# A change to a kernel

A Trainium2 kernel in Tile. Each change is traced through the code before it is run; then its result is given, and at the end why.

## The inputs

From the reference program:

~~~python
D_MODEL = 1024
BATCH = 1
SEQ = 1024
DEPTH = 1
GRID_W = 64
CTX_LEN = 256
S5_WIDTH = 512
S5_GROUP_CH = 16
S5_GROUPS = S5_WIDTH // S5_GROUP_CH
S5_STATE = 64
DT_MIN = 1e-3
DT_MAX = 1e-1
CONV_WIDTH = 512
CONV_K = 3
N_EXPERT_GROUPS = 4
EXPERTS_PER_GROUP = 8
N_EXPERTS = N_EXPERT_GROUPS * EXPERTS_PER_GROUP
EXPERT_FF = 512
TOP_K_IN_GROUP = 2
EXPERT_BLOCK = 128
IN_PROJ_WIDTH = S5_WIDTH + 3 * CONV_WIDTH + 2 * D_MODEL
ALPHA = (2.0 * DEPTH) ** 0.25
BETA = (8.0 * DEPTH) ** -0.25
LN_EPS = 1e-6
POS_BASE = 10000.0
kernel_name = 'hybrid_s5_shortconv_hmoe_prefix_block'
~~~

The reference program's inputs, by name, type and shape:

~~~text
x: float32 [1, 1024, 1024]
c: float32 [1, 1024]
ctx: float32 [1, 256, 1024]
c_ctx: float32 [1024]
w_ada: float32 [1, 1024, 6144]
b_ada: float32 [1, 6144]
w_in: float32 [1, 1024, 4096]
s5_log_dt_f: float32 [1, 32]
s5_a_re_f: float32 [1, 32, 64]
s5_a_im_f: float32 [1, 32, 64]
s5_b_re_f: float32 [1, 32, 64, 16]
s5_b_im_f: float32 [1, 32, 64, 16]
s5_c_re_f: float32 [1, 32, 16, 64]
s5_c_im_f: float32 [1, 32, 16, 64]
s5_log_dt_b: float32 [1, 32]
s5_a_re_b: float32 [1, 32, 64]
s5_a_im_b: float32 [1, 32, 64]
s5_b_re_b: float32 [1, 32, 64, 16]
s5_b_im_b: float32 [1, 32, 64, 16]
s5_c_re_b: float32 [1, 32, 16, 64]
s5_c_im_b: float32 [1, 32, 16, 64]
s5_d: float32 [1, 32, 16]
s5_w_glu_val: float32 [1, 512, 1024]
s5_w_glu_gate: float32 [1, 512, 1024]
conv_w: float32 [1, 3, 512]
conv_w_out: float32 [1, 512, 1024]
w_o: float32 [1, 1024, 1024]
ln1_g: float32 [1, 1024]
ln1_b: float32 [1, 1024]
router_w_group: float32 [1, 1024, 4]
router_b_group: float32 [1, 4]
router_w_expert: float32 [1, 1024, 32]
router_b_expert: float32 [1, 32]
exp_w_gate: float32 [1, 32, 1024, 512]
exp_w_up: float32 [1, 32, 1024, 512]
exp_w_down: float32 [1, 32, 512, 1024]
ln2_g: float32 [1, 1024]
ln2_b: float32 [1, 1024]
~~~

## The kernel

This version passes the check below. Parts that the changes do not touch are left out, as marked.

~~~python
import math
from itertools import count
from contextlib import ExitStack
import concourse.bass as bass
import concourse.tile as tile
from concourse import mybir
from concourse.masks import make_identity
from concourse._compat import with_exitstack
F32 = mybir.dt.float32
F32R = mybir.dt.float32r
BF16 = mybir.dt.bfloat16
I32 = mybir.dt.int32
AF = mybir.ActivationFunctionType
ALU = mybir.AluOpType
AX = mybir.AxisListType
PSUM = bass.MemoryType.PSUM
DRAM = bass.MemoryType.DRAM
P = 128
T = 1024
D = 1024
NT = T // P
NK = D // P
NE = 32
FF = 512
NPAIR = 16
CH = 8
NJ = T // CH
NJC = 32
ALPHA = 2.0 ** 0.25
EPS = 1e-6
SLOTS = 128
NB = 8
BIG = 128.0
HUGE = 1e30
MAGIC = 12582912.0
# ... lines 36 to 43 left out
def block_kernel(ctx: ExitStack, tc: tile.TileContext, I, out):
    nc = tc.nc
    V, S, G, PE = nc.vector, nc.scalar, nc.gpsimd, nc.tensor
    def pool(stack, name, bufs=1, **kw):
        return stack.enter_context(tc.tile_pool(name=name, bufs=bufs, reuse_waits="tile", **kw))
    const = pool(ctx, "const")
    scratch = pool(ctx, "scratch", space=DRAM)
    ld = nc.sync.dma_start
    def dram(name, shape, dtype=F32):
        return scratch.tile(shape, dtype, tag=name, name=name)
    def sb(pl, name, shape, dtype=F32, **kw):
        return pl.tile(shape, dtype, tag=kw.pop("tag", name), name=name, **kw)
# ... lines 56 to 75 left out
    S.activation(sc, sc, AF.Silu)
    def split(hi, lo, src, eng=None):
        S.activation(hi, src, AF.Copy)
        (eng or V).tensor_tensor(lo, src, hi.bitcast(F32), op=ALU.subtract)
    def mm3(ps, a, b, first, last):
        PE.matmul(ps, a[0], b[0], start=first, stop=False)
        PE.matmul(ps, a[0], b[1], start=False, stop=False)
        PE.matmul(ps, a[1], b[0], start=False, stop=last)
    def ln_stats(pl, src):
        st = sb(pl, "st", [P, 2, 6])
        V.bn_stats(st[:, 0, :], src[:, 0:512])
        V.bn_stats(st[:, 1, :], src[:, 512:1024])
        mv = sb(pl, "mv", [P, 2])
        V.bn_aggr(mv, st)
        ve = sb(pl, "ve", [P, 1])
        V.tensor_scalar(ve, mv[:, 1:2], EPS, None, op0=ALU.add)
        rs = sb(pl, "rs", [P, 1])
        G.tensor_tensor(rs, ve, neghalf, op=ALU.pow)
        return mv[:, 0:1], rs
# ... lines 95 to 113 left out
    MARK = object()
    def prep_small(sp, sa, sbm):
        sh = [P, 2, NPAIR]
        def t(name):
            return sb(sp, name, sh, bufs=1)
        are, aim = sa[:, 0:2, :], sa[:, 2:4, :]
# ... lines 120 to 149 left out
        V.tensor_scalar(kk, th, INV2PI, MAGIC, op0=ALU.mult, op1=ALU.add)
        yield
        V.tensor_scalar(kk, kk, MAGIC, None, op0=ALU.subtract)
# ... lines 153 to 156 left out
        V.tensor_scalar(th, th, 0.5, None, op0=ALU.mult)
# ... lines 158 to 170 left out
        V.scalar_tensor_tensor(t1, sn, 1.0, th, op0=ALU.add, op1=ALU.mult)
        yield
        V.tensor_scalar(cs, cs, 1.0, None, op0=ALU.add)
        yield
        V.scalar_tensor_tensor(sn, t1, 2.0, cs, op0=ALU.mult, op1=ALU.mult)
# ... lines 176 to 234 left out
        def bro(ap):
            return ap.unsqueeze(3).to_broadcast([P, 2, NPAIR, 16])
# ... lines 237 to 250 left out
    GN, DN = 6, 4
    RW, XT, XN, MR = {}, {}, {}, {}
    SEQ = [0, 1, ("c", 0), ("c", 1), 2, 3, 4, 5, 6, 7]
    def load_x(x):
        if x < len(SEQ):
            k = SEQ[x]
            XT[x] = sb(lp, "xt", [P, D], bufs=4)
            ld(XT[x], I["x"][k] if type(k) is int else I["ctx"][k[1]])
    def load_g(g):
        RW["g", g] = sb(rawp, "raw", [P, 2, NK, P], bufs=GN)
        ld(RW["g", g], I["w_ada"][2 * g:2 * g + 2].rearrange("n p k c -> p n k c"))
    def load_d(d):
        RW["d", d] = sb(rawp, "rawd", [P, NK, P], bufs=DN)
        ld(RW["d", d], I["w_ada"][2 * GN + d])
    def load_u(i):
        RW["u", i] = sb(ep, "raw", [P, 2, 512], bufs=2)
        ld(RW["u", i], I["w_u"][i])
    mt_ps = sb(ps1, "mt", [P, 16, 2])
    ROW = {}
    def ada_pe(g):
        w = RW.pop(("g", g))
        pr = sb(ps1, "pu", [P, 512], bufs=2)
        for k in range(NK):
            PE.matmul(pr[0:2, 0:256], sc[:, k, :], w[:, :, k, :], start=(k == 0), stop=(k == NK - 1))
        ROW[g] = sb(rawp, "row", [2, 256], bufs=3)
        S.activation(ROW[g], pr[0:2, 0:256], AF.Copy)
        if g:
            ada_tp(g - 1)
    def ada_tp(g):
        for z in range(2):
            PE.transpose(mt_ps[:, 2 * g + z, :], ROW[g][:, z * P:(z + 1) * P], ident[0:2, 0:2])
    def ada_dve(d):
        w = RW.pop(("d", d))
        acc = sb(rawp, "acc", [P, 2, P], bufs=DN)
        for k in range(NK):
            for v in range(2):
                if k == 0:
                    V.tensor_scalar(acc[:, v], w[:, 0, :], sc[:, 0, v:v + 1], None, op0=ALU.mult)
                else:
                    V.scalar_tensor_tensor(acc[:, v], w[:, k, :], sc[:, k, v:v + 1], acc[:, v], op0=ALU.mult, op1=ALU.add)
                yield
        ACC.append(acc)
    def ada_sum(d):
        for v in range(2):
            PE.matmul(mt_ps[:, 2 * GN + d, v:v + 1], ACC[d][:, v], ones, start=True, stop=True)
    ACC = []
    PP = {}
    def pos_pe(x):
        if x < len(SEQ) and type(SEQ[x]) is int:
            PP[x] = sb(ps1, "pp", [P, 512])
            PE.matmul(PP[x], sel[:, SEQ[x], :], cemb, start=True, stop=True)
    def pos_pool(x):
        if x < len(SEQ) and type(SEQ[x]) is int:
            G.tensor_tensor(XT[x][:, 0:512], XT[x][:, 0:512], posr, op=ALU.add)
    def ln_a(x):
        if x >= len(SEQ):
            return
        xt = XT[x]
        if x in PP:
            V.tensor_add(xt[:, 512:1024], xt[:, 512:1024], PP.pop(x))
            ld(xs_d[SEQ[x]], xt)
        MR[x] = ln_stats(lp, xt)
    def ln_n(x):
        if x < len(SEQ):
            XN[x] = sb(lp, "xn", [P, D], bufs=3)
            V.tensor_scalar(XN[x], XT.pop(x), *MR.pop(x), op0=ALU.subtract, op1=ALU.mult)
    TM = {}
    def ln_t(x):
# ... lines 319 to 323 left out
        for q in range(2):
# ... lines 325 to 328 left out
            for z in range(4):
                c = 4 * q + z
                S.activation(TM[x, q][:, z, :], pt[:, z, :], AF.Identity,
                             scale=modT[:, 8 + c, which:which + 1], bias=modT[:, c, which:which + 1])
    def ln_h(x, q, eng):
        if x >= len(SEQ):
            return
        k = SEQ[x]
        off = k * P if type(k) is int else CO + k[1] * P
        tm = TM.pop((x, q))
        a, b = hh[:, 4 * q:4 * q + 4, off:off + P], hl[:, 4 * q:4 * q + 4, off:off + P]
        V.tensor_copy(a, tm)
        eng.tensor_tensor(b, tm, a.bitcast(F32), op=ALU.subtract)
    wuh = sb(wup, "wuh", [P, NK, 512], F32R)
    wul = sb(wup, "wul", [P, NK, 512], F32R)
    def split_u(i, eng):
        split(wuh[:, 2 * i:2 * i + 2], wul[:, 2 * i:2 * i + 2], RW.pop(("u", i)), eng)
    def gemm_x(i):
        pu = sb(ps1, "pu", [P, 512], bufs=2)
        for k in range(NK):
            mm3(pu, (hh[:, k, i * P:(i + 1) * P], hl[:, k, i * P:(i + 1) * P]), (wuh[:, k, :], wul[:, k, :]), k == 0, k == NK - 1)
        S.activation(uj[:, :, i, :], pu.rearrange("p (g c) -> p g c", c=16), AF.Copy)
    UT, UC = {}, {}
    def ctx_gemm(m):
        pu = sb(ps1, "pu", [P, 512], bufs=2)
        for k in range(NK):
            mm3(pu[:, 0:256], (wuh[:, k, m * P:(m + 1) * P], wul[:, k, m * P:(m + 1) * P]),
                (hh[:, k, CO:T], hl[:, k, CO:T]), k == 0, k == NK - 1)
        UT[m] = sb(lp, "ut", [P, 256])
        S.activation(UT[m], pu[:, 0:256], AF.Copy)
    def ctx_t1(m):
        UC[m] = sb(ep, "ucj", [NJC, 8, CH, 16], bufs=2)
        for q in range(2):
            pt = sb(ps1, "tp", [P, 4, P], bufs=3)
            for z in range(4):
                s_ = 4 * q + z
                PE.transpose(pt[0:NJC, z, :], UT[m][:, s_ * NJC:(s_ + 1) * NJC], ident)
            V.tensor_copy(UC[m][:, :, 4 * q:4 * q + 4, :].rearrange("p g s c -> p s g c"),
                          pt[0:NJC].rearrange("p s (g c) -> p s g c", c=16))
    def ctx_t2(m):
        pt = sb(ps1, "tp", [P, 512], bufs=3)
        for z in range(8):
            PE.transpose(pt[:, z * NJC:(z + 1) * NJC], UC[m][:, z].rearrange("p s c -> p (s c)"), ident[0:NJC, 0:NJC])
        split(uch[:, 8 * m:8 * m + 8], ucl[:, 8 * m:8 * m + 8], pt[:, 0:256].rearrange("p (a b) -> p a b", a=8))
    UNITS = [("m", 0), ("m", 1), ("m", 2)]
# ... lines 374 to 376 left out
    COL = {"z": 0, "b": 4, "c": 8, "m": 12}
    UW, WS = {}, {}
    def load_unit(i):
        if i < len(UNITS):
            UW[i] = sb(rawq, "raw", [P, NK, P])
            ld(UW[i], I["w_r"][COL[UNITS[i][0]] + UNITS[i][1]])
    def split_unit(i):
        if i < len(UNITS):
            WS[i] = sb(wq, "wh", [P, NK, P], F32R), sb(wq, "wl", [P, NK, P], F32R)
            split(*WS[i], UW.pop(i), G)
    CO = T - 2 * P
    small = prep_small(lp, sa, sbm)
    def chain(*gens):
        for g in gens:
            yield from g
    def weave2(*gens):
        live = list(gens)
        while live:
            for g in list(live):
                if next(g, live) is live:
                    live.remove(g)
# ... lines 398 to 418 left out
    def take(g, n):
        for _ in range(n):
            if next(g, MARK) is MARK:
                return
            yield
# ... lines 424 to 451 left out
    hl = sb(hp, "hl", [P, NK, T], F32R)
# ... lines 453 to 484 left out
        for _ in take(small, 1 if x < 7 else 18 if x == 7 else 3):
# ... lines 486 to 501 left out
    def half_mm(i, n):
        pg = sb(psg, f"g{n}", [P, 512])
        wh, wl = WS[i]
        for k in range(NK):
            mm3(pg, (wh[:, k, :], wl[:, k, :]), (hh[:, k, n * 512:(n + 1) * 512], hl[:, k, n * 512:(n + 1) * 512]),
                k == 0, k == NK - 1)
        if n:
            del WS[i]
        return pg
    CV = {}
    def post(i, n, pg):
# ... lines 513 to 522 left out
        elif kind == "c":
            v = CV[m][0]
            V.tensor_mul(v[:, c], pg, v[:, c])
            if n:
# ... lines 527 to 530 left out
                L = T - P
                def edge(t_, t0):
                    return t_[:, t0 * P:(t0 + 1) * P].rearrange("p (r j) -> p r j", j=8)
                a0, a7, v0, v7 = edge(ac, 0), edge(ac, 7), edge(v, 0), edge(v, 7)
# ... lines 535 to 542 left out
    DF = []
    def later(dst, src):
        DF.append((dst, src))
    def flush():
        for dst, src in DF:
            ld(dst, src)
        DF.clear()
    def half(before=(), after=()):
# ... lines 551 to 573 left out
    QN = 4
# ... lines 575 to 578 left out
    cvp = pool(pp, "cvp")
    def cmul(eng, n, q, tab, d, lo, a, b, c_, d_, op_re, op_im):
        sl = slice(QN * q, QN * q + QN)
        def pw(r):
            return tab[:, d, r, sl, lo:lo + CH].unsqueeze(3).to_broadcast(full)
        def mt(ap):
            return ap[:, sl].unsqueeze(2).to_broadcast(full)
        re, im = (sb(sp, f"c{n}{z}", full, bufs=2 - n) for z in "ri")
        x, y = (sb(sp, f"c{n}{z}", full) for z in "xy")
        eng.tensor_tensor(re, pw(0), mt(a), op=ALU.mult)
        eng.tensor_tensor(x, pw(1), mt(b), op=ALU.mult)
        eng.tensor_tensor(im, pw(0), mt(c_), op=ALU.mult)
        eng.tensor_tensor(y, pw(1), mt(d_), op=ALU.mult)
        eng.tensor_tensor(re, re, x, op=op_re)
        eng.tensor_tensor(im, im, y, op=op_im)
        return re, im
    def prep_v(q, d):
        tab, lo = (pd, 1) if d == 0 else (pa, 0)
# ... lines 597 to 617 left out
        rr = []
# ... lines 619 to 638 left out
            rh, rl = (sb(sk, f"r{x}", [P, QN, 2, P], F32R) for x in "hl")
# ... lines 640 to 645 left out
        kh, kl = (sb(sk, f"k{x}", [32, QN, 272], F32R) for x in "hl")
# ... lines 647 to 649 left out
    def prep_m(q):
        for s in range(CH):
            ld(w_d[q][:, :, s * 16:(s + 1) * 16, 256:384].rearrange("n g c x -> (n g) c x"),
               k_d[q].rearrange("n q (h c) x -> (n q h) c x", h=2)[:, :, (8 - s) * 16:(16 - s) * 16])
        yield
    AR = {}
    def ada_to(raw, pl):
        AR["raw"], AR["pl"] = raw, pl
    BR = {}
    def ada_rest(q):
        w = sb(*AR["raw"], [P, NK, P])
# ... lines 661 to 663 left out
            BR[0] = sb(AR["pl"], "br", [1, 2 * P])
            ld(BR[0], I["b_ada"][0:1, 2048 + q * P:2048 + (q + 2) * P])
        acc = sb(AR["pl"], "acc", [P, P])
# ... lines 667 to 671 left out
            BR[1] = sb(AR["pl"], "mr", [1, 2 * P])
# ... lines 673 to 680 left out
    AQ = []
    def ada_start():
        g_ = next(aq, None)
        if g_ is not None:
            AQ.append(g_)
            next(g_)
    def ada_slot(more):
        if AC:
            next(AC.pop(0), None)
        if AQ:
            AC.append(AQ.pop(0))
            next(AC[0])
        if more:
            ada_start()
    AC = []
    ada_to((rawq, "raw"), acp)
    HP = 20
    before, after = [[] for _ in range(HP + 8)], [[] for _ in range(HP + 8)]
# ... lines 699 to 724 left out
    WT, UP, VJ = {}, {}, {}
    def in_w(pr):
        if pr < NPAIR:
            WT[pr] = sb(s5w, "w", [P, 2, 2, 384], F32R, bufs=3)
            for n in range(2):
                ld(WT[pr][:, n].bitcast(F32), w_d[pr // 4][n, 2 * (pr % 4):2 * (pr % 4) + 2].rearrange("g s c -> s g c"))
    def in_a(pr, pt):
        for h in range(2):
            g = 2 * pr + h
            PE.transpose(pt[:, h * P:(h + 1) * P], uj[:, g].rearrange("p s c -> p (s c)"), ident)
        uh, ul = sb(s5w, "uh", [P, 2, P], F32R), sb(s5w, "ul", [P, 2, P], F32R)
        split(uh, ul, pt[:, 0:256].rearrange("p (a b) -> p a b", a=2))
        UP[pr] = uh, ul
# ... lines 738 to 773 left out
    def scan_step(buf, i):
        cur, new = (buf[:, i + x, :].rearrange("p (d r q) -> p d r q", d=2, r=2) for x in range(2))
        t = [sb(s5w, f"sa{d}", [P, 2, 2, NPAIR], bufs=2) for d in range(2)]
        for d in range(2):
            V.tensor_tensor(t[d], cur[:, d].unsqueeze(2).to_broadcast([P, 2, 2, NPAIR]), kc[:, d], op=ALU.mult)
        for r in range(2):
            for d in range(2):
                V.tensor_tensor(new[:, d], new[:, d], t[d][:, r], op=ALU.add)
# ... lines 782 to 800 left out
    def scans():
        for i in range(NJC):
            scan_step(vc, i)
            yield
        V.tensor_copy(vs[:, 0, :], vc[:, NJC, :])
        yield
        for i in range(NJ):
            scan_step(vs, i)
            yield
    sc_ = scans()
    def steps(n):
        for _ in range(n):
            next(sc_, None)
        yield
# ... lines 815 to 825 left out
    RS = {}
    def ro_w(pr):
        if pr < NPAIR:
            for h in range(2):
                s_ = slice(64 * h, 64 * h + 64)
                for n in range(2):
                    ld(rpad[pr % 2][s_, n, :, h * P:(h + 1) * P].bitcast(F32), r_d[n, pr, s_])
    def ro_a(pr):
        if pr < NPAIR:
            sh_, sl_ = RS[pr] = sb(rp, "ssh", [P, 4, P], F32R), sb(rp, "ssl", [P, 4, P], F32R)
            for d in range(2):
                src = vs[:, 0:NJ, :].rearrange("p j (d r q) -> p d r q j", d=2, r=2)[:, d, :, pr, :]
                if d == 1:
                    src = src[:, :, ::-1]
                split(sh_[:, 2 * d:2 * d + 2], sl_[:, 2 * d:2 * d + 2], src, G)
        yield
# ... lines 842 to 844 left out
        py = sb(pst, "t", [P, 512])[:, 0:256]
# ... lines 846 to 873 left out
    gt = pool(gts, "gt", 2, side="right")
# ... lines 875 to 884 left out
    def ya_t(m):
        for q in range(2):
            pt = sb(pst, "t", [P, 4, P])
            for z in range(4):
                PE.transpose(pt[:, z, :], ys[:, m, 4 * q + z, :], ident)
            split(yh[:, m, q * 512:(q + 1) * 512], yl[:, m, q * 512:(q + 1) * 512], pt.rearrange("p a b -> p (a b)"))
    WN = ("w_cout", "w_gate", "w_val")
    GR, WG, SG, PS = {}, {}, {}, {}
    def glu_load(m, xs=(1, 2, 0)):
        for x in xs if m < NK else ():
            GR[m, x] = sb(ga, "gr", [P, 4, P])
            ld(GR[m, x], I[WN[x]][m])
    def glu_split(m, xs=(1, 2, 0), eng=G):
        for x in xs if m < NK else ():
            WG[m, x] = sb(gw if x else gw2, f"wh{x}", [P, 4, P], F32R), sb(gw if x else gw2, f"wl{x}", [P, 4, P], F32R)
            split(*WG[m, x], GR.pop((m, x)), eng)
    def vb_load(i):
        GR["v", i] = sb(ga, "gr", [P, 512])
        ld(GR["v", i], vb_d[i // 2, :, (i % 2) * 512:(i % 2 + 1) * 512])
    def vb_split(i, eng):
        m, c = i // 2, slice((i % 2) * 512, (i % 2 + 1) * 512)
        split(vh[:, m, c], vl[:, m, c], GR.pop(("v", i)), eng)
    def sig_load(m, n):
        if m < NK:
            SG[m, n] = sb(gt, "sga", [P, 512]), sb(gt, "sgb", [P, 512])
            for t_, r in zip(SG[m, n], (m, 8 + m)):
                ld(t_, sig_d[r, :, n * 512:(n + 1) * 512])
    def glu_mm(m, n, x, ks=range(4)):
        if ks[0] == 0:
            PS[m, n, x] = sb(psA, ("po", "pg")[x], [P, 512]) if x < 2 else sb(pst, "t", [P, 512])
        a, b = WG[m, x]
        rh, rl = (yh, yl) if x else (vh, vl)
        c = slice(n * 512, (n + 1) * 512)
        for k in ks:
            mm3(PS[m, n, x], (a[:, k, :], b[:, k, :]), (rh[:, k, c], rl[:, k, c]), k == 0, k == 3)
    def glu_post(m, n):
        sga, sgb = SG.pop((m, n))
        po, pg, pv = (PS.pop((m, n, x)) for x in range(3))
        sgm = sb(gt, "sgm", [P, 512])
        S.activation(sgm, pg, AF.Sigmoid)
        G.tensor_tensor(sgm, sgm, sga, op=ALU.mult)
        V.tensor_mul(sgb, po, sgb)
        V.tensor_mul(sga, pv, sgm)
        V.tensor_add(sga, sga, sgb)
        for z in range(4):
            split(MG[4 * n + z][:, 0, m, :], MG[4 * n + z][:, 1, m, :], sga[:, z * P:(z + 1) * P])
# ... lines 931 to 939 left out
    next(ro_b(13))
    next(ro_a(15))
    ya_t(2)
    glu_split(0, (2,), V)
    vb_load(2)
    vb_split(0, G)
    vb_load(3)
    next(ro_b(14))
    next(ro_b(15))
    for n in range(2):
        glu_mm(0, n, 1, range(3))
# ... lines 951 to 972 left out
    mid.close()
    late = pool(ctx, "late")
    g2 = sb(late, "g2b", [P, D])
    tbf = sb(late, "tbf", [P, 2, NE, 3])
    tbi = sb(late, "tbi", [P, 2, NE, 3], I32)
    nbi = sb(late, "nbi", [P, NE], I32)
    nbm = sb(late, "nbm", [P, 1], I32)
    nbp = sb(late, "nbp", [P, NE], I32)
    rank = sb(late, "rank", [P, NT, 2])
    k2 = sb(late, "k2", [P, NT, 2, NE], BF16)
    vals = sb(late, "vals", [P, NT, 2, 6], BF16)
    iota = sb(late, "iota", [P, 2 * P])
    iotab = sb(late, "iotab", [P, 2 * P], BF16)
    bigp = pool(ctx, "big", NT)
    MG = [sb(bigp, "raw", [P, 2, NK, P], F32R) for _ in range(NT)]
    ld(g2, mod_d[0].partition_broadcast(P))
    gxs = ExitStack()
    gx = pool(gxs, "gx", 2, side="right")
    ada_to((gx, "aw"), gx)
    for m in range(NK):
        glu_split(m + 1)
        glu_load(m + 2)
        if m == 7:
            for n in range(2):
                glu_mm(m, n, 0)
        for n in range(2):
            for x in range(3):
                if (m, n, x) not in PS:
                    glu_mm(m, n, x)
            if m == 7 and n:
                break
            glu_post(m, n)
            sig_load(m + 1, n)
            flush()
            if 2 * m + n:
                ada_slot(2 * m + n < 13)
    gxs.close()
    ph4.close()
    gpool = pool(ctx, "gran")
    xgs = [sb(gpool, "xg0", [P, D])]
    hip, lop = pool(ctx, "hi", NK), pool(ctx, "lo", NK)
    ph5 = ExitStack()
    o2 = pool(ph5, "o2", 2, side="right")
    op = pool(ph5, "wo", side="right")
    q1 = pool(ph5, "rq", side="right")
    def granule(dtype=F32R, x=0):
        a, b = (hip, lop) if x < NK else (hi2, lo2)
        return sb(a, "hi", [P, D], dtype), sb(b, "lo", [P, D], dtype)
    OW, WO = [], []
    for i in range(NK):
        OW.append(sb(lop, "lo", [P, D]) if i < 4 else sb(o2, ("tt", "x1")[i % 2], [P, D]))
        ld(OW[i], I["w_o"][i])
        if i == 3:
            flush()
    def wo_make(i, e1, e2):
        e1.tensor_tensor(OW[i], OW[i], g2, op=ALU.mult)
        WO.append(granule())
        split(*WO[i], OW[i], e2)
    for i in range(3):
        wo_make(i, G if i % 2 else V, V)
    glu_post(7, 1)
    pgs.close()
    tps.close()
    ps5 = pool(ph5, "ps5", space=PSUM)
    for i in range(3, NK):
        wo_make(i, G if i in (3, 6) else V, G if i == 4 else V)
    lg = sb(q1, "lg", [P, NT, 36])
    NX = 3
    G.memset(xgs[0], 0.0)
    TT, X1, H2, XA_ = {}, {}, {}, {}
    def load_xa(i):
        XA_[i] = sb(gt, "sga", [P, 512]), sb(gt, "sgb", [P, 512])
        for n in range(2):
            ld(XA_[i][n], xs_d[i, :, n * 512:(n + 1) * 512])
    load_xa(0)
    l1g, l1b = sb(op, "l1g", [P, D]), sb(op, "l1b", [P, D])
    ld(l1g, I["ln1_g"].partition_broadcast(P))
    ld(l1b, I["ln1_b"].partition_broadcast(P))
    bc = {}
    for n, nm in ((1, "sh2"), (2, "sc2")):
        bc[nm] = sb(op, nm, [P, D])
        ld(bc[nm], mod_d[n].partition_broadcast(P))
    V.tensor_scalar(bc["sc2"], bc["sc2"], 1.0, None, op0=ALU.add)
    rw = sb(op, "rw", [P, NK, 36])
    ld(rw, I["w_rt"])
    rb = sb(op, "rb", [P, 36])
    ld(rb, I["b_rt"].partition_broadcast(P))
    ii = sb(o2, "ht", [P, NK, P], bufs=1)[:, 0:2].rearrange("p a b -> p (a b)").bitcast(I32)
    G.iota(ii, [[1, 2 * P]], base=0, channel_multiplier=0)
    V.tensor_copy(iota, ii)
    V.tensor_copy(iotab, ii)
    i128 = sb(q1, "i128", [P, 8])
    V.tensor_scalar(i128, iota[:, 0:8], -BIG, None, op0=ALU.add)
    io8 = iota[:, 0:8]
    pid = sb(q1, "pid", [P, 1], I32)
    G.iota(pid, [[0, 1]], base=0, channel_multiplier=1)
    pidf = sb(q1, "pidf", [P, 1])
    V.tensor_copy(pidf, pid)
    lt = sb(q1, "lt", [P, P], BF16)
    V.tensor_scalar(lt, iota[:, 0:P], pidf, None, op0=ALU.is_gt)
    onb = sb(q1, "onb", [P, P], BF16)
    V.memset(onb, 1.0)
    mb = sb(q1, "mb", [P, NT, NE], BF16)
    V.tensor_scalar(vals[:, :, :, 0].rearrange("p a b -> p (a b)"), pidf.to_broadcast([P, 2 * NT]), 1.0, None, op0=ALU.add)
    V.tensor_copy(vals[:, :, :, 1], iota[:, 0:NT].unsqueeze(2).to_broadcast([P, NT, 2]))
    V.tensor_copy(vals[:, :, :, 2], iota[:, 0:2].unsqueeze(1).to_broadcast([P, NT, 2]))
    def pick(pl, i, eng=V):
        rr = sb(pl, "rr", [P, 2, 6, NE], BF16, bufs=3)
        return rr, eng.tensor_tensor(rr, k2[:, i].unsqueeze(2).to_broadcast([P, 2, 6, NE]),
                                   vals[:, i].unsqueeze(3).to_broadcast([P, 2, 6, NE]), op=ALU.mult)
    def place(pl, i, b0, rr, ps, hold=None):
        oa = sb(pl, "oa", [P, 2, 2 * P], BF16, bufs=3)
        if b0:
            yield V.scalar_tensor_tensor(oa, iota.unsqueeze(1).to_broadcast([P, 2, 2 * P]), float(SLOTS * b0),
                                         rank[:, i].unsqueeze(2).to_broadcast([P, 2, 2 * P]), op0=ALU.add, op1=ALU.is_equal)
        else:
            for x in range(2):
                yield V.tensor_scalar(oa[:, x], iotab, rank[:, i, x:x + 1], None, op0=ALU.is_equal)
        if hold is not None:
            hold.append((i, oa, rr))
        else:
            place_pe(i, oa, rr, ps)
    def place_pe(i, oa, rr, ps):
        for x in range(2):
            for b in range(2):
                PE.matmul(ps[b], oa[:, x, b * P:(b + 1) * P], rr[:, x].rearrange("p f e -> p (f e)"),
                          start=(i == 0 and x == 0 and b == 0), stop=(i == NT - 1 and x == 1 and b == 1))
    def decode(pl, ps, out, ints):
        us = []
        for b in range(2):
            v = ps[b].rearrange("p (f e) -> p f e", f=6)
            u = sb(pl, f"u{b}", [P, 6, NE], bufs=1) if pl else sb(gt, "sgm", [P, 6, NE])
            us.append(u)
            V.tensor_copy(u[:, 0:2], v[:, 0:2])
            V.scalar_tensor_tensor(u[:, 0], u[:, 1], float(P), u[:, 0], op0=ALU.mult, op1=ALU.add)
            for dst in (out, ints)[::-1] if ints is not None else (out,):
                V.tensor_scalar(dst[:, b, :, 0], u[:, 0], -1.0, None, op0=ALU.add)
            yield
        for b, u in enumerate(us):
            V.tensor_copy(u[:, 2:6], ps[b].rearrange("p (f e) -> p f e", f=6)[:, 2:6])
            V.scalar_tensor_tensor(u[:, 2], u[:, 2], float(T), u[:, 0], op0=ALU.mult, op1=ALU.add)
            for dst in (out, ints) if ints is not None else (out,):
                V.tensor_scalar(dst[:, b, :, 1], u[:, 2], -1.0, None, op0=ALU.add)
            V.tensor_tensor(u[:, 3], u[:, 3], u[:, 4], op=ALU.add)
# ... lines 1117 to 1120 left out
    STOP = object()
    def route(i0, n):
        def t(name, *w):
            return sb(q1, name, [P, 4] + list(w))[:, 0:n]
        def bro(ap, w):
            return ap.to_broadcast([P, n, w])
        def first_max(src, w, mx, oh):
            io = i128[:, 0:w].unsqueeze(1).to_broadcast([P, n, w])
            tmp, idx = t(f"tmp{w}", w), t(f"idx{w}", 1)
            yield V.tensor_reduce(mx, src, axis=AX.X, op=ALU.max)
            yield V.tensor_tensor(tmp, src, bro(mx, w), op=ALU.is_equal)
            yield V.scalar_tensor_tensor(tmp, tmp, -BIG, io8[:, 0:w].unsqueeze(1).to_broadcast([P, n, w]), op0=ALU.mult, op1=ALU.add)
            yield V.tensor_reduce(idx, tmp, axis=AX.X, op=ALU.min)
            yield V.tensor_tensor(oh, io, bro(idx, w), op=ALU.is_equal)
        ts = slice(i0, i0 + n)
        gl, el = lg[:, ts, 0:4], lg[:, ts, 4:36]
        gm, go, m1, o1, m2, o2_ = t("gm", 1), t("go", 4), t("m1", 1), t("o1", 8), t("m2", 1), t("o2", 8)
        yield from first_max(gl, 4, gm, go)
        k2r = sb(gt, "sgm", [P, n, 2, NE])
        es4 = k2r[:, :, 0, :].rearrange("p n (g e) -> p n g e", g=4)
        es, e2 = t("es", 8), t("e2", 8)
        yield V.tensor_tensor(es4, el.rearrange("p n (g e) -> p n g e", g=4), go.unsqueeze(3).to_broadcast([P, n, 4, 8]), op=ALU.mult)
        yield V.tensor_reduce(es, es4.rearrange("p n g e -> p n e g"), axis=AX.X, op=ALU.add)
        yield from first_max(es, 8, m1, o1)
        yield V.scalar_tensor_tensor(e2, o1, -HUGE, es, op0=ALU.mult, op1=ALU.add)
        yield from first_max(e2, 8, m2, o2_)
        for x, o_ in enumerate((o1, o2_)):
            yield V.tensor_tensor(k2[:, ts, x].rearrange("p n (g e) -> p n g e", g=4), go.unsqueeze(3).to_broadcast([P, n, 4, 8]),
# ... lines 1149 to 1152 left out
        yield V.tensor_tensor(ge, gl, bro(gm, 4), op=ALU.subtract)
# ... lines 1154 to 1163 left out
        yield V.tensor_reduce(rs, w1, axis=AX.X, op=ALU.add)
        gs = t("gs", 1)
        yield V.tensor_reduce(gs, ge, axis=AX.X, op=ALU.add)
        yield V.tensor_tensor(rs, rs, gs, op=ALU.mult)
        yield V.reciprocal(rs, rs)
        yield V.tensor_tensor(w1, w1, bro(rs, 2), op=ALU.mult)
# ... lines 1170 to 1174 left out
        yield V.tensor_reduce(rank[:, ts], k2r, axis=AX.X, op=ALU.add)
    def tables(i0, n, eng, hold=None):
        for i in range(i0, i0 + n):
            rr, op_ = pick(q1, i, eng)
            yield op_
            yield from place(q1, i, 0, rr, tabp, hold)
    def affine(dst, src, mu, rs, gain, bias, eng):
        V.scalar_tensor_tensor(dst, src, mu, gain, op0=ALU.subtract, op1=ALU.mult)
        if eng is V:
            V.scalar_tensor_tensor(dst, dst, rs, bias, op0=ALU.mult, op1=ALU.add)
        else:
            S.activation(dst, dst, AF.Copy, scale=rs)
            G.tensor_tensor(dst, dst, bias, op=ALU.add)
    def gemm_o(i, mid=()):
        mid = dict(mid)
        pm = [sb(ps5, f"pm{n}", [P, 512], bufs=2) for n in range(2)]
        for k, n in [(k, n) for k in range(NK) for n in range(2)] if i < NT - 1 else [(k, n) for n in range(2) for k in range(NK)]:
            if n == 0 and k in mid:
                mid[k]()
            mm3(pm[n], (MG[i][:, 0, k, :], MG[i][:, 1, k, :]),
                [w[:, n * 512:(n + 1) * 512] for w in WO[k]], k == 0, k == NK - 1)
        return pm
# ... lines 1197 to 1209 left out
        G.tensor_tensor(rs, ve, neghalf, op=ALU.pow)
        for _ in range(4):
            next(fill, None) if fill else None
        out.extend((mv[:, 0:1], rs))
    def affine_h(dst, src, mu, rs, gain, bias):
        a, b = slice(0, 640), slice(640, 1024)
        for c in (b, a):
            V.scalar_tensor_tensor(dst[:, c], src[:, c], mu, gain[:, c], op0=ALU.subtract, op1=ALU.mult)
        S.activation(dst[:, b], dst[:, b], AF.Copy, scale=rs)
        G.tensor_tensor(dst[:, b], dst[:, b], bias[:, b], op=ALU.add)
        V.scalar_tensor_tensor(dst[:, a], dst[:, a], rs, bias[:, a], op0=ALU.mult, op1=ALU.add)
# ... lines 1221 to 1223 left out
        tt = sb(o2, "tt", [P, D])
# ... lines 1225 to 1229 left out
        yield from stats(tt, o, fill=fill)
        X1[i] = sb(o2, "x1", [P, D])
# ... lines 1232 to 1234 left out
    def stage_b(i, fill=()):
        x1 = X1.pop(i)
        o = []
        yield from stats(x1, o, fill=fill)
        h2 = H2[i] = sb(o2, "h2", [P, D])
        if i < 6:
            affine(h2, x1, *o, bc["sc2"], bc["sh2"], G)
        else:
            affine_h(h2, x1, *o, bc["sc2"], bc["sh2"])
        yield
        ld(h2_d[i * P:(i + 1) * P, :], h2)
    def stage_ab(i, fill):
        pm = PM.pop(i)
        xa = XA_.pop(i)
        tt = sb(o2, "tt", [P, D])
        st = sb(o2, "st", [P, 2, 6], bufs=4)
        for n in range(2):
            c = slice(n * 512, (n + 1) * 512)
            V.scalar_tensor_tensor(tt[:, c], xa[n], ALPHA, pm[n], op0=ALU.mult, op1=ALU.add)
            V.bn_stats(st[:, n, :], tt[:, c])
        o = []
        x1 = sb(o2, "x1", [P, D])
        for _ in stats(tt, o, st, fill):
            pass
        affine_h(x1, tt, *o, l1g, l1b)
        first_hi(0)
        first_hi(1)
        ld(x1_d[i], x1)
        o = []
        for _ in stats(x1, o, fill=fill):
            pass
        h2 = H2[i] = sb(o2, "h2", [P, D])
        affine_h(h2, x1, *o, bc["sc2"], bc["sh2"])
        ld(h2_d[i * P:(i + 1) * P, :], h2)
    HT = {}
    def stage_c1(i):
        ht = HT[i] = sb(o2, "ht", [P, NK, P], bufs=1)
        h2 = H2.pop(i)
        for q in range(2):
            pt = sb(ps5, "tp", [P, 4, P], bufs=2)
            for z in range(4):
                PE.transpose(pt[:, z, :], h2[:, (4 * q + z) * P:(4 * q + z + 1) * P], ident)
            S.activation(ht[:, 4 * q:4 * q + 4], pt, AF.Copy)
    def stage_c2(i):
        ht = HT.pop(i)
        pl = PL[i] = misc[:, 36 * (i % 3):36 * (i % 3) + 36]
        for k in range(NK):
            PE.matmul(pl, ht[:, k, :], rw[:, k, :], start=(k == 0), stop=(k == NK - 1))
    def logits(i, pl):
        V.tensor_add(lg[:, i, :], pl, rb)
        yield
    def weave(main, side, lead=0):
        for _ in range(lead):
            next(main, None)
        live = [main, side]
        while live:
            for g in list(live):
                if next(g, live) is live:
                    live.remove(g)
    POOL_LO = ((1, 1), (3, 1), (4, 1), (5, 1))
    RAW = {}
    seq = [8 * (x % 4) + x // 4 for x in range(NE)]
    order = []
    for e in range(NE + 1):
        order += [(e, 0), (e, 1), (e - 1, 4), (e - 1, 5), (e, 2), (e, 3)]
    ahead = iter([x for x in order if 0 <= x[0] < NE])
    XL = []
    def dma_w():
        x = next(ahead, None)
        if x is not None:
            RAW[x] = sb(bigp, "raw", [P, 2 * D])
            ld(RAW[x], I["w_exp"][seq[x[0]], x[1]])
        elif len(XL) < 5:
            t_ = sb(bigp, "raw", [P, 2, D])
            if len(XL) < 4:
                ld(t_, x1_d[2 * len(XL):2 * len(XL) + 2].rearrange("t p d -> p t d"))
            else:
                ld(t_[:, 0], I["ln2_g"].partition_broadcast(P))
                ld(t_[:, 1], I["ln2_b"].partition_broadcast(P))
            XL.append(t_)
    GR = []
    SP = {}
    gi = count(NK)
    def first_hi(x):
        i, n = divmod(x, 2)
        GR.append(granule())
        S.activation(GR[x][0], RAW[0, i][:, n * D:(n + 1) * D], AF.Copy)
    def first_lo(x, eng):
        i, n = divmod(x, 2)
        eng.tensor_tensor(GR[x][1], RAW[0, i][:, n * D:(n + 1) * D], GR[x][0].bitcast(F32), op=ALU.subtract)
        SP[0, i, n] = GR[x]
    def gather(xg, e, b):
        if e < NE:
            G.indirect_dma_start(out=xg, out_offset=None, in_=h2_d,
                                 in_offset=bass.IndirectOffsetOnAxis(ap=tbi[:, b, seq[e], 0:1], axis=0),
                                 bounds_check=T - 1, oob_is_err=False)
    PM = {}
    none = iter(())
    PL = {}
    def until_stop(g):
        for x in g:
            if x is STOP:
                return
            yield x
    def run(g):
        for _ in g:
            pass
    def take_lo(xs, eng):
        for x in xs:
            first_lo(x, eng)
            if x % 2:
                del RAW[0, x // 2]
                dma_w()
    r0, r1, r2 = route(0, 4), route(4, 3), route(7, 1)
    held = []
    def place_held():
        for h in held:
            place_pe(*h, tabp)
        held.clear()
    for s in range(NT):
        if s + 1 < NT:
            load_xa(s + 1)
        if s == 2:
            ld(g2, mod_d[3].partition_broadcast(P))
        mid = {}
        if s >= 2:
# ... lines 1361 to 1372 left out
        if s >= 1:
            m.append(stage_b(s - 1, fill))
        weave(chain(*m), until_stop(r0) if s == 5 else none, 8)
    dma_w()
# ... lines 1377 to 1398 left out
    dec = decode(None, tabp, tbf, tbi)
    next(dec)
    gather(xgs[0], 0, 0)
    run(dec)
    pc = misc[:, 128:128 + NE]
    for i in range(NT):
        PE.matmul(pc, onb, mb[:, i, :], start=(i == 0), stop=(i == NT - 1))
    V.tensor_scalar(nbi, pc, 127.0, None, op0=ALU.add)
    V.tensor_scalar(nbi, nbi, 7, None, op0=ALU.logical_shift_right)
    V.tensor_reduce(nbm, nbi, axis=AX.X, op=ALU.max)
    by_seq = nbi.rearrange("p (g m) -> p m g", g=4)
    nbs = sb(q1, "nbs", [P, NE], I32)
    V.tensor_copy(nbs.rearrange("p (m g) -> p m g", g=4), by_seq)
    V.tensor_tensor(nbp[:, 0:NE - 1], nbs[:, 0:NE - 1], nbs[:, 1:NE], op=ALU.max)
    ph5.close()
    gts.close()
    mo = ExitStack()
    psm = pool(mo, "psm", space=PSUM)
    xgp = pool(mo, "xg", side="right")
    ws_ = ExitStack()
    wk = pool(ws_, "wk", side="right")
    hi2, lo2 = pool(mo, "hi2", 2), pool(mo, "lo2", 2)
    xos = [sb(xgp, f"xo{i}", [P, D]) for i in range(2)]
    xgs += [sb(xgp, f"xg{i}", [P, D]) for i in range(1, NX)]
    def spl(e, i, parts=(0, 1), refill=True):
        if e >= NE:
            return
        for n in parts:
            a, b = granule(x=next(gi) % (NK + 2))
            split(a, b, RAW[e, i][:, n * D:(n + 1) * D], G if (i, n) in POOL_LO else V)
            SP[e, i, n] = (a, b)
        if 1 in parts:
            del RAW[e, i]
            if refill:
                dma_w()
    def piece(e, i, k, n):
        z, w = n * k // D, n * k % D
        return tuple(t_[:, w:w + n] for t_ in SP[e, i, z])
    def xhalf(xg, q, nm="x"):
        x = q if nm == "x" else 0
        xh, xl = sb(wk, f"{nm}h{x}", [P, 4, P], F32R), sb(wk, f"{nm}l{x}", [P, 4, P], F32R)
        pt = sb(psm, "tp", [P, 4, P], bufs=2)
        for z in range(4):
            PE.transpose(pt[:, z, :], xg[:, (4 * q + z) * P:(4 * q + z + 1) * P], ident)
        split(xh, xl, pt)
        return xh, xl
    def part(e, q, o, xs, ps_):
        for z in range(4):
            mm3(ps_, (xs[0][:, z, :], xs[1][:, z, :]), piece(e, 2 * q + o, z, FF), q == 0 and z == 0, q == 1 and z == 3)
    def act(pgu, nm="sg"):
        sg = sb(wk, nm, [P, FF])
        S.activation(sg, pgu[0], AF.Silu)
        V.tensor_mul(sg, sg, pgu[1])
        return sg
    def hsplit(hf, a="hh", b="hl"):
        a, b = sb(wk, a, [P, 4, P], F32R), sb(wk, b, [P, 4, P], F32R)
        pt = sb(psm, "tp", [P, 4, P], bufs=2)
        for k in range(4):
            PE.transpose(pt[:, k, :], hf[:, k * P:(k + 1) * P], ident)
        split(a, b, pt)
        return a, b
    def down(e, hs, py):
        for k in range(4):
            w = piece(e, 4 + k // 2, k % 2, D)
            for n in range(2):
                c = slice(n * 512, (n + 1) * 512)
                mm3(py[n], (hs[0][:, k, :], hs[1][:, k, :]), (w[0][:, c], w[1][:, c]), k == 0, k == 3)
    def weigh(py, e, b):
        yt = sb(wk, "yt", [P, D])
        for n in range(2):
            c = slice(n * 512, (n + 1) * 512)
            V.scalar_tensor_tensor(yt[:, c], py[n], tbf[:, b, seq[e], 2:3], g2[:, c], op0=ALU.mult, op1=ALU.mult)
        return yt
    def emit(py, e, b):
        scatter(weigh(py, e, b), e, b)
    def scatter(yt, e, b):
        G.indirect_dma_start(out=y_d, out_offset=bass.IndirectOffsetOnAxis(ap=tbi[:, b, seq[e], 1:2], axis=0),
                             in_=yt, in_offset=None, bounds_check=2 * T - 1, oob_is_err=False)
    def over(e, q, banks):
        xs = xhalf(xos[e % 2], q, "o")
        for o in range(2):
            part(e, q, o, xs, banks[o])
    full = xgs[0][:, 0:NB * NE * 3].rearrange("p (b e f) -> p b e f", b=NB, e=NE)
    def more(e, wf, banks, banks2):
        sh = sb(wk, "shift", [P, NB - 2, 3])
        V.tensor_copy(tbf[:, 1, seq[e], :], full[:, 2, seq[e], :])
        V.tensor_copy(tbi[:, 1, seq[e], :], full[:, 2, seq[e], :])
        V.tensor_copy(sh[:, 0:NB - 3], full[:, 3:NB, seq[e], :])
        V.tensor_copy(full[:, 2:NB - 1, seq[e], :], sh[:, 0:NB - 3])
        gather(xos[0], e, 1)
        def tr(src, nm, n):
            o = sb(wk, nm, [P, 4, P])
            pt = sb(psm, "tp", [P, 4, P], bufs=2)
            for z in range(4):
                PE.transpose(pt[:, z, :], src[:, (4 * n + z) * P:(4 * n + z + 1) * P], ident)
            S.activation(o, pt, AF.Copy)
            return o
        for q in range(2):
            xt = tr(xos[0], "xf", q)
            for o in range(2):
                for z in range(4):
                    PE.matmul(banks[o], xt[:, z, :], wf[2 * (2 * q + o) + z // 2][:, (z % 2) * FF:(z % 2 + 1) * FF],
                              start=(q == 0 and z == 0), stop=(q == 1 and z == 3))
        ht = tr(act(banks, "so"), "xf", 0)
        for k in range(4):
            for n in range(2):
                PE.matmul(banks2[n], ht[:, k, :], wf[8 + k][:, n * 512:(n + 1) * 512],
                          start=(k == 0), stop=(k == 3))
        emit(banks2, e, 1)
    NBV = {}
    def get_nb(e):
        if e not in NBV:
            NBV[e] = load_nb(e)
        return NBV[e]
    def load_pair(e):
        return nc.values_load(nbp[0:1, e:e + 1], min_val=0, max_val=NB)
    def load_nb(e):
        return nc.values_load(nbi[0:1, seq[e]:seq[e] + 1] if type(e) is int else e[0:1, :], min_val=0, max_val=NB)
    GU = [[sb(psm, f"{x}{i}", [P, FF]) for x in "gu"] for i in range(2)]
    ybank = [sb(psm, f"y{n}", [P, 512]) for n in range(2)]
    XA = xhalf(xgs[0], 0)
    XB = xhalf(xgs[0], 1)
# ... lines 1521 to 1533 left out
    gather(xgs[0], NX, 0)
    zt = sb(wk, "yt", [P, D])
    G.memset(zt, 0.0)
    scatter(zt, NE - 1, 0)
# ... lines 1538 to 1541 left out
    YT = []
    def overflow(wf):
        tp = [GU[1][0][:, b * 192:(b + 1) * 192] for b in range(2)]
        for b0 in range(2, NB, 2):
            for i in range(NT):
                rr, _ = pick(wk, i)
                for _ in place(wk, i, b0, rr, tp):
                    pass
            for _ in decode(wk, tp, full[:, b0:b0 + 2], None):
                pass
        for e in range(NE):
            nb = load_nb(e)
            with tc.If(nb > 2):
                for i in range(12):
                    ld(wf[i], I["w_exp"][seq[e], i // 2, :, (i % 2) * D:(i % 2 + 1) * D])
                with tc.For_i(2, nb, 1):
                    more(e, wf, GU[0], GU[1])
    def y_load(i):
        for n, y in enumerate(YT[i]):
            ld(y, y_d[n * T + i * P:n * T + (i + 1) * P, :])
    def y_raw():
        y = sb(bigp, "raw", [P, 2, D])
        YT.append((y[:, 0], y[:, 1]))
    for e in range(NE):
        nxt = e + 1 < NE
        A, B = GU[e % 2], GU[(e + 1) % 2]
        part(e, 1, 0, XB, A[0])
        if nxt:
            XA = xhalf(xgs[(e + 1) % NX], 0)
        part(e, 1, 1, XB, A[1])
        spl(e + 1, 1)
        with tc.If(get_nb(e) > 1):
            over(e, 1, B)
            sgo = act(B, "so")
# ... lines 1576 to 1587 left out
        if nxt:
            spl(e, 5)
            XB = xhalf(xgs[(e + 1) % NX], 1)
            gather(xgs[(e + 1) % NX], e + 1 + NX, 0)
            part(e + 1, 0, 1, XA, B[1])
        with tc.If((load_pair(e) if nxt else get_nb(e)) > 1):
            with tc.If(get_nb(e) > 1):
                h_ = hsplit(sgo, "oh0", "ol0")
                banks = [sb(psm, "tp", [P, 512], bufs=2) for _ in range(2)]
                down(e, h_, banks)
                emit(banks, e, 1)
            if nxt:
                with tc.If(get_nb(e + 1) > 1):
                    over(e + 1, 0, A)
        if not nxt:
            wf = sum([list(granule(F32, next(gi) % (NK + 2))) for _ in range(6)], [])
            with tc.If(load_nb(nbm) > 2):
                overflow(wf)
            for _ in range(3):
                y_raw()
            YT += [wf[2 * i:2 * i + 2] for i in range(5)]
            for i in range(NT):
                y_load(i)
            tk = sb(wk, "tk", [P, NT])
            V.scalar_tensor_tensor(tk, iota[:, 0:NT], -float(P), tbf[:, 0, seq[e], 0:1].to_broadcast([P, NT]), op0=ALU.mult, op1=ALU.add)
            oh = xgs[2]
            for i in range(NT):
                V.tensor_scalar(oh[:, i * P:(i + 1) * P], iota[:, 0:P], tk[:, i:i + 1], None, op0=ALU.is_equal)
        down(e, hs, ybank)
        spl(e + 1, 2)
        spl(e + 1, 3)
        if nxt:
            emit(ybank, e, 0)
        spl(e + 2, 0)
    def y_add(i):
        if i < NT:
            for eng, c in ((G, slice(0, YC)), (V, slice(YC, D))):
                eng.tensor_tensor(YT[i][0][:, c], YT[i][0][:, c], YT[i][1][:, c], op=ALU.add)
    def y_sum(i):
        if i < NT:
            V.scalar_tensor_tensor(XL[i // 2][:, i % 2], XL[i // 2][:, i % 2], ALPHA, YT[i][0], op0=ALU.mult, op1=ALU.add)
    banks = [GU[0], GU[1], [sb(psm, "tp", [P, 512], bufs=2) for _ in range(2)], ybank]
    def y_pe(i, first):
        for n in range(2) if i < NT else ():
            c = slice(n * 512, (n + 1) * 512)
            a, b = (oh[:, i * P:(i + 1) * P], yt[:, c]) if first else (ident, XL[i // 2][:, i % 2, c])
            PE.matmul(banks[i % 4][n], a, b, start=first, stop=not first)
    YC = 640
# ... lines 1636 to 1643 left out
    def bias(i):
        G.tensor_tensor(YT[i][0], YT[i][0], XL[4][:, 1], op=ALU.add)
        ld(out[i], YT[i][0])
    for i in range(NT):
        ps_ = banks[i % 4]
        st = sb(wk, "st", [P, 2, 6], bufs=2)
        for n in range(2):
            V.bn_stats(st[:, n, :], ps_[n])
        mv, ve, rs = sb(wk, "mv", [P, 2], bufs=2), sb(wk, "ve", [P, 1], bufs=2), sb(wk, "rs", [P, 1], bufs=2)
        V.bn_aggr(mv, st)
        V.tensor_scalar(ve, mv[:, 1:2], EPS, None, op0=ALU.add)
        G.tensor_tensor(rs, ve, neghalf, op=ALU.pow)
# ... lines 1656 to 1689 left out
    def hn(a):
        return a.reshape((NPAIR, P) + a.shape[2:]).swapaxes(0, 1)
    a = []
    for nm in ("s5_a_re", "s5_a_im"):
# ... lines 1694 to 1724 left out
def _build(nc, arrays):
    I = {n: nc.dram_tensor(f"in_{n}", a.shape, mybir.dt.from_np(a.dtype), kind="ExternalInput").ap()
         for n, a in arrays.items()}
    out = nc.dram_tensor("out_0", (NT, P, D), F32, kind="ExternalOutput").ap()
    with tile.TileContext(nc) as tc:
        block_kernel(tc, I, out)
def kernel(**inputs):
    import numpy as np
    import concourse.bacc as _bacc
    from concourse.bass_utils import run_bass_kernel_spmd as _run
    arrays = _layout(inputs)
    nc = _bacc.Bacc("TRN2", target_bir_lowering=False, num_devices=1)
    _build(nc, arrays)
    r = _run(nc, [{f"in_{n}": a for n, a in arrays.items()}], core_ids=[0])
    o = r.results[0]["out_0"]
    return np.ascontiguousarray(o.transpose(1, 0, 2)).reshape(1, T, D)
~~~

## The check

Each version is built for the chip and then run in the instruction-level simulator with its race detector on. The run must end, and the outputs must be finite and agree with the reference within bounds. A version can fail by a data race, a semaphore race, a deadlock, NaN or inf, wrong values, a read of memory that it has not written, or a refusal by the build. The simulator fills memory that was never written with NaN and refuses most reads of bytes that still belong to an earlier tile. Tile gives a tile its slot at its first write; tiles of one tag take their slots in the order in which the code first writes them, while other ready work may be reordered; a deadlock over slots is found when the kernel is built.

## Change 1, to the kernel above

~~~diff
--- before.py
+++ after.py
@@ -1299,13 +1299,17 @@
         order += [(e, 0), (e, 1), (e - 1, 4), (e - 1, 5), (e, 2), (e, 3)]
     ahead = iter([x for x in order if 0 <= x[0] < NE])
     XL = []
+    rn = count()
+    def raw(shape):
+        n = next(rn) - NT
+        return sb(big2 if n >= 0 and 2 <= n % 9 < 3 else bigp, "raw", shape)
     def dma_w():
         x = next(ahead, None)
         if x is not None:
-            RAW[x] = sb(bigp, "raw", [P, 2 * D])
+            RAW[x] = raw([P, 2 * D])
             ld(RAW[x], I["w_exp"][seq[x[0]], x[1]])
         elif len(XL) < 5:
-            t_ = sb(bigp, "raw", [P, 2, D])
+            t_ = raw([P, 2, D])
             if len(XL) < 4:
                 ld(t_, x1_d[2 * len(XL):2 * len(XL) + 2].rearrange("t p d -> p t d"))
             else:
@@ -1417,14 +1421,17 @@
     xgp = pool(mo, "xg", side="right")
     ws_ = ExitStack()
     wk = pool(ws_, "wk", side="right")
-    hi2, lo2 = pool(mo, "hi2", 2), pool(mo, "lo2", 2)
+    hi2, lo2 = pool(mo, "hi2", 1), pool(mo, "lo2", 1)
+    big2 = pool(mo, "big2", 1)
+    for _ in range(1):
+        dma_w()
     xos = [sb(xgp, f"xo{i}", [P, D]) for i in range(2)]
     xgs += [sb(xgp, f"xg{i}", [P, D]) for i in range(1, NX)]
     def spl(e, i, parts=(0, 1), refill=True):
         if e >= NE:
             return
         for n in parts:
-            a, b = granule(x=next(gi) % (NK + 2))
+            a, b = granule(x=next(gi) % 9)
             split(a, b, RAW[e, i][:, n * D:(n + 1) * D], G if (i, n) in POOL_LO else V)
             SP[e, i, n] = (a, b)
         if 1 in parts:
@@ -1560,7 +1567,7 @@
         for n, y in enumerate(YT[i]):
             ld(y, y_d[n * T + i * P:n * T + (i + 1) * P, :])
     def y_raw():
-        y = sb(bigp, "raw", [P, 2, D])
+        y = raw([P, 2, D])
         YT.append((y[:, 0], y[:, 1]))
     for e in range(NE):
         nxt = e + 1 < NE
@@ -1600,7 +1607,7 @@
                 with tc.If(get_nb(e + 1) > 1):
                     over(e + 1, 0, A)
         if not nxt:
-            wf = sum([list(granule(F32, next(gi) % (NK + 2))) for _ in range(6)], [])
+            wf = sum([list(granule(F32, next(gi) % 9)) for _ in range(6)], [])
             with tc.If(load_nb(nbm) > 2):
                 overflow(wf)
             for _ in range(3):
~~~

### Trace

1. The diff, hunk by hunk.
   - A counter `rn` and a helper `raw(shape)` are added. Call number c gives n = c − 8, and n ≥ 0 with n % 9 == 2 goes to pool `big2`; every other call goes to `bigp`, tag `raw`.
   - `dma_w` takes both its weight tiles and its `XL` tiles through `raw`.
   - `hi2` and `lo2` drop from 2 slots to 1. A one-slot pool `big2` is opened, and one extra `dma_w()` is issued.
   - `spl` numbers its granules modulo 9 instead of 10.
   - `y_raw` goes through `raw`.
   - The six `wf` granules are numbered modulo 9.

2. Space. A granule tile is [P, D] at 4 bytes, or 4096 bytes per partition. Removing one `hi2` and one `lo2` slot gives back 8192. A `raw` tile is 2·1024·4 = 8192, which `big2` adds. The sum is unchanged, so space does not refuse it.

3. Operands. The tiles keep their shapes, dtypes and SBUF placement. The moved loads are still `nc.sync` DMAs into SBUF from DRAM. No engine rule changes.

4. Is `big2` bound when `raw` first needs it? That is call 10, n = 2. Eight calls fill the slots that `MG` leaves, and each `del RAW[0, x // 2]` in `take_lo` adds one. The calls to `take_lo` before `ph5.close()` lie in lines left out. If two precede the new pool, the added `dma_w()` is exactly n = 2. If three or more do, the name is unbound. The printed lines do not settle this, so it stays a side risk.

5. Rotation of the raw tiles, taking two earlier refills. `order` loads (0,0),(0,1),(0,2),(0,3),(1,0),(1,1),(0,4),(0,5),(1,2),… The loop splits (1,1), then (0,4) in a left-out line, then (0,5),(1,2),(1,3),(2,0), which is the same order. Call 10 goes to `big2`, and n = 11 follows the release of load 10, the previous holder. The middle trips repeat with period 9. At the end 192 weight loads, 5 `XL` loads and 3 `y_raw` tiles make 200 calls. The last has n = 191, 191 % 9 = 2, so it goes to `big2`, last used by n = 182. That is load 190, (31,4), already split by then. Eight tiles (5 + 3) are live among nine slots, so this place closes.

6. Granules at the start. The first eight belong to (0,0) to (0,3), and `gi = count(NK)` gives (1,0) numbers 8 and 9. Number 8 is in `hi2`. Number 9 now reuses slot 0, holding the first half of (0,0), where it used to have a fresh slot. Its readers are `part(0, 0, 0, …)` and any `over(0, 0, …)`, in left-out lines before the loop, so their order against `spl(1, 0)` is not visible. No finding here.

7. Granules in the first trips.
   - `spl(1, 1)`, numbers 10 and 11, replaces (0,0,1) and (0,1,0), which `part(0, 1, …)` does not read.
   - `spl(0, 4)`, 12 and 13, replaces (0,1,1) and (0,2,0). The latter is last read by `over(e, 1, B)` in the first `tc.If`.
   - `spl(0, 5)` replaces (0,2,1) and (0,3,0), read by the same block.
   - `spl(1, 2)`, 16 and 17, replaces (0,3,1) and (1,0,0). The latter is last read by `over(e + 1, 0, A)` in the second `tc.If`, printed earlier.
   - `spl(1, 3)` replaces (1,0,1) and (1,1,0), read in that block too.
   - `spl(2, 0)`, 20 and 21, replaces (1,1,1) and (0,4,0). `down(e, hs, ybank)` stands just above it.
   - In trip 1, `spl(2, 1)` replaces (0,4,1) and (0,5,0), also past `down`.
   
   Every old reader precedes the new writer, so the middle of the loop holds with nine.

8. The last trip, e = 31. No weight remains beyond (31,5), so the last four granules are the halves of (31,4) and (31,5). The main reader of those four is `down(e, hs, ybank)`. Before it stands
   `wf = sum([list(granule(F32, next(gi) % 9)) for _ in range(6)], [])`
   and `with tc.If(load_nb(nbm) > 2): overflow(wf)`. Four live granules plus six for `wf` make ten. The passing code had exactly ten: `wf` ended on the slots of (31,1), (31,2), (31,3), whose reads were over. Nine slots hold only nine.

9. Which tiles collide? With 384 numbers used (0 to 383), `wf` takes 384 to 389 and (31,4) has 380 and 381. Number 389 and number 380 both have residue 2, so both are in `hip`/`lop`. Of 380 to 389 only 386 is residue 8 and goes to `hi2`/`lo2`. Nine granules are therefore asked of the eight slots of `hip` and of `lop`. The tiles are `wf[10]` and `wf[11]`.

10. Are those two ever written? `YT` takes `wf[2 * i:2 * i + 2]` for five values of i, so only `wf[0]` to `wf[9]`. But `overflow` has `for i in range(12): ld(wf[i], …)`, which writes both. That code is traced at build time whether or not any expert overflows, so inputs with `nbm` ≤ 2 do not avoid it.

11. Can the slot come free first? The first write of `wf[10]` lies inside the `tc.If`, scheduled as a discrete unit. The slot's old tile, (31,4,0), is released only after the matmuls of `down(31, hs, ybank)`, after that block in the code. The block cannot finish being placed until the slot is free, and the reader that frees it waits beyond the block. The one escape would be the scheduler moving all those PE matmuls ahead of the whole block. Their operands are ready and `ybank` is not used in `overflow`, so no printed data dependence forbids that, but nothing requires it either. The Trainium skill does not say.

12. Could it instead overwrite or read stale bytes? Tile gives the slot only after release, so a shortage becomes a wait. A race or stale read does not follow.

13. Weighing. The shortage at `wf`, ten granules for nine slots with the release behind the block that needs it, follows from printed lines and does not depend on data. The unbound `big2` and the early `spl(1, 0)` depend on unseen lines. The forecast is a slot deadlock found at the build, with some chance that `down` is moved ahead and the version passes.

Verdict before the run: it deadlocks (chance of passing: 21 in 100).

### Result

The version deadlocked.

~~~text
DeadlockException: Deadlock detected!
Tile hi_19283 (needed by I-19309, BassTileConditionalBlock from kernel.py::1611) is waiting for a slot of tag 'hi' (without tag= or offset=, a tile's tag is its name) of pool 'hi' (bufs=8); only 4 of that tag's slots are held (by hi_19212, hi_19216, hi_19220, hi_19224), but this control-flow block can't start until as many are free as its body uses.
If the tiles on a line above must be live at the same time, raise bufs= for their tag or give some of them another tag.
  line 1744, in kernel: _build(nc, arrays)
  line 1736, in _build: with tile.TileContext(nc) as tc:
~~~

## Trying a fix

Steps 8 and 9 found it: the 4 held tiles of pool `hi` are the halves of (31,4) and (31,5); the block at 1611 needs five more of its 8 slots. A repair must leave that block four, housing `wf[10]` and `wf[11]` elsewhere.

~~~diff
--- before.py
+++ after.py
@@ -1608,9 +1608,9 @@
                     over(e + 1, 0, A)
         if not nxt:
-            wf = sum([list(granule(F32, next(gi) % 9)) for _ in range(6)], [])
-            with tc.If(load_nb(nbm) > 2):
-                overflow(wf)
             for _ in range(3):
                 y_raw()
+            wf = sum([list(granule(F32, next(gi) % 9)) for _ in range(5)], [])
+            with tc.If(load_nb(nbm) > 2):
+                overflow(wf + list(YT[0]))
             YT += [wf[2 * i:2 * i + 2] for i in range(5)]
             for i in range(NT):
~~~

Granules 384 to 388 ask four slots of `hip`, beside four held, and one of `hi2`. The two displaced tiles become halves of `YT[0]`, whose later load Tile orders after the block. Five `XL` tiles plus one raw tile fit `bigp`, and the raw calls keep their numbering, so `big2` still gets one. The new risk is that this raw tile is first written inside the conditional block; `wf[0]` to `wf[9]` already behave so. A hidden second fault remains possible. Chance of passing: 85 in 100.

The patched version passed the check.

The run confirms that four `hip` slots suffice for the block and that the raw tile fits; the patched version was not run on a chip. The patch cures the fault and keeps nine granules and `big2`. It gives up having `YT[0]` apart from the block, which now takes that raw slot first. "A repair must leave that block four" is too strong: raising pools `hi` and `lo` to nine slots each would also do, given the space for it.

## Why change 1 failed

The deciding rule is in the message: a conditional block cannot start until as many slots are free as its body uses. The slots in the way are freed by `down(e, hs, ybank)`, which stands after the block. `overflow` writes all twelve `wf` tiles and is traced whatever the data. Before the change ten granule slots protected these lines: numbers modulo 10 gave `wf` four `hip` slots and both `hi2` slots, and the other four of `hip` stayed with (31,4) and (31,5).

On a chip. The build stops while the instructions are being ordered, so no program exists and nothing reaches a chip.

The trace in hindsight. The forecast was right. Steps 8, 9 and 11 decided it. A detail in step 8 is false: "`wf` ended on the slots of (31,1), (31,2), (31,3)". In the passing code 384 to 389 replace 374 to 379, which are the halves of (30,5), (31,2) and (31,3). The escape left open in step 11, that `down` is moved ahead, is settled by the message: the block waited. The unbound `big2` of step 4 is settled too, since `_build` traced the whole kernel before the error. Steps 4, 5 and 6 rested partly on left-out lines; the patched version leaves those places as they were and passed the check.

To carry over. When a change cuts the slots of a rotating pool, count for each conditional block all the slots its body first writes against those held at its start by tiles whose last reader stands in or after the block, at the last trip as well as the first.
